# A shorter start and end of the trunk kernel: first norm folded into a diagonal matmul, column gains, split first weight load, split last store

A Trainium2 kernel in Tile, reviewed for correctness before it was run.

## The reference

~~~python
import math
import jax, jax.numpy as jnp
from jax import lax
import numpy as np
D_MODEL = 1024
BATCH = 1
SEQ = 256
DEPTH = 2
D_MIX = D_MODEL
SSD_INNER = D_MIX // 2
SSD_HEAD_DIM = 64
SSD_HEADS = SSD_INNER // SSD_HEAD_DIM
SSD_GROUPS = 2
SSD_STATE = 128
SSD_CONV = 4
SSD_CHUNK = 128
SSD_XBC = SSD_INNER + 2 * SSD_GROUPS * SSD_STATE
POOL_WIDTH = D_MIX // 4
POOL_GROUPS = 4
POOL_GROUP_DIM = POOL_WIDTH // POOL_GROUPS
ATTN_WIDTH = D_MIX - SSD_INNER - POOL_WIDTH
ATTN_HEAD_DIM = 64
ATTN_HEADS = ATTN_WIDTH // ATTN_HEAD_DIM
ROPE_DIM = ATTN_HEAD_DIM // 4
ROPE_THETA = 500000.0
MOBA_BLOCK = 256
MOBA_TOPK = 3
MOBA_QCHUNK = 64
D_FF = 2816
RMS_EPS = 1e-6
OFF_Z = 0
OFF_XBC = OFF_Z + SSD_INNER
OFF_DT = OFF_XBC + SSD_XBC
OFF_POOL = OFF_DT + SSD_HEADS
OFF_Q = OFF_POOL + POOL_WIDTH
OFF_K = OFF_Q + ATTN_WIDTH
OFF_V = OFF_K + ATTN_WIDTH
IN_COLS = OFF_V + ATTN_WIDTH
kernel_name = "hymba_ssd_pool_moba_macaron"
def _rmsnorm(x, g):
    x32 = x.astype(jnp.float32)
    y = x32 * lax.rsqrt(jnp.mean(x32 * x32, axis=-1, keepdims=True) + RMS_EPS)
    return y.astype(x.dtype) * g
def _swiglu(h, wg, wu, wd):
    return (jax.nn.silu(h @ wg) * (h @ wu)) @ wd
def _partial_rope(t, pos):
    half = ROPE_DIM // 2
    inv_freq = ROPE_THETA ** (-jnp.arange(0, ROPE_DIM, 2, dtype=jnp.float32) / ROPE_DIM)
    ang = pos[:, None] * inv_freq[None, :]
    cos = jnp.cos(ang)[None, :, None, :]
    sin = jnp.sin(ang)[None, :, None, :]
    t32 = t[..., :ROPE_DIM].astype(jnp.float32)
    x1, x2 = t32[..., :half], t32[..., half:]
    rot = jnp.concatenate([x1 * cos - x2 * sin, x2 * cos + x1 * sin], axis=-1).astype(t.dtype)
    return jnp.concatenate([rot, t[..., ROPE_DIM:]], axis=-1)
def _ssd_chunked(xdt, dA, Bm, Cm):
    b, S, H, P = xdt.shape
    G = SSD_GROUPS
    HG = H // G
    N = Bm.shape[-1]
    L = SSD_CHUNK
    nc = S // L
    x = xdt.reshape(b, nc, L, G, HG, P)
    a = dA.reshape(b, nc, L, G, HG).transpose(0, 3, 4, 1, 2)
    Bc = Bm.reshape(b, nc, L, G, N)
    Cc = Cm.reshape(b, nc, L, G, N)
    a_cs = jnp.cumsum(a, axis=-1)
    causal = jnp.tril(jnp.ones((L, L), dtype=bool))
    seg = jnp.exp(jnp.where(causal, a_cs[..., :, None] - a_cs[..., None, :], -jnp.inf))
    cb = jnp.einsum('bclgn,bcsgn->bgcls', Cc, Bc)
    y_diag = jnp.einsum('bgcls,bghcls,bcsghp->bclghp', cb, seg, x)
    decay_in = jnp.exp(a_cs[..., -1:] - a_cs)
    states = jnp.einsum('bclgn,bghcl,bclghp->bcghpn', Bc, decay_in, x)
    chunk_decay = jnp.exp(a_cs[..., -1])
    def step(h, inp):
        st, dec = inp
        return h * dec[..., None, None] + st, h
    h0 = jnp.zeros(states.shape[:1] + states.shape[2:], states.dtype)
    _, prev = lax.scan(step, h0, (jnp.moveaxis(states, 1, 0), jnp.moveaxis(chunk_decay, -1, 0)))
    prev = jnp.moveaxis(prev, 0, 1)
    y_off = jnp.einsum('bclgn,bcghpn,bghcl->bclghp', Cc, prev, jnp.exp(a_cs))
    return (y_diag + y_off).reshape(b, S, H, P)
def _ssd_mixer(z, xbc, dt_raw, conv_w, conv_b, dt_bias, a_log, d_skip, norm_g):
    b, S, C = xbc.shape
    xbc = lax.conv_general_dilated(
        xbc, conv_w[:, None, :], window_strides=(1,), padding=[(SSD_CONV - 1, 0)],
        dimension_numbers=('NWC', 'WIO', 'NWC'), feature_group_count=C)
    xbc = jax.nn.silu(xbc + conv_b)
    gn = SSD_GROUPS * SSD_STATE
    xs = xbc[..., :SSD_INNER].reshape(b, S, SSD_HEADS, SSD_HEAD_DIM)
    Bm = xbc[..., SSD_INNER:SSD_INNER + gn].reshape(b, S, SSD_GROUPS, SSD_STATE)
    Cm = xbc[..., SSD_INNER + gn:].reshape(b, S, SSD_GROUPS, SSD_STATE)
    dt = jax.nn.softplus((dt_raw + dt_bias).astype(jnp.float32))
    A = -jnp.exp(a_log.astype(jnp.float32))
    y = _ssd_chunked(xs * dt[..., None], dt * A, Bm, Cm)
    y = y + d_skip[:, None] * xs
    y = y.reshape(b, S, SSD_INNER).astype(z.dtype)
    return _rmsnorm(y * jax.nn.silu(z), norm_g)
def _pool_mixer(u, pool_w, pool_scale):
    S = u.shape[1]
    c = jnp.cumsum(u.astype(jnp.float32), axis=1)
    t = jnp.arange(1, S + 1, dtype=jnp.float32)
    outs = []
    for g in range(POOL_GROUPS):
        w = 2 ** (g + 1)
        sl = slice(g * POOL_GROUP_DIM, (g + 1) * POOL_GROUP_DIM)
        cg = c[..., sl]
        shifted = jnp.pad(cg, ((0, 0), (w, 0), (0, 0)))[:, :S]
        mean = (cg - shifted) / jnp.minimum(t, float(w))[None, :, None]
        outs.append(jnp.einsum('bsc,cd->bsd', (mean - u[..., sl]).astype(u.dtype), pool_w[g]))
    return jnp.concatenate(outs, axis=-1) * pool_scale
def _moba_attention(q, k, v):
    b, S, H, Dh = q.shape
    q = q.transpose(0, 2, 1, 3)
    k = k.transpose(0, 2, 1, 3)
    v = v.transpose(0, 2, 1, 3)
    nb = -(-S // MOBA_BLOCK)
    sp = nb * MOBA_BLOCK
    topk = min(MOBA_TOPK, nb)
    pad = ((0, 0), (0, 0), (0, sp - S), (0, 0))
    k_pad = jnp.pad(k, pad)
    v_pad = jnp.pad(v, pad)
    kb = k_pad.reshape(b, H, nb, MOBA_BLOCK, Dh)
    vb = v_pad.reshape(b, H, nb, MOBA_BLOCK, Dh)
    k_mean = jnp.mean(kb.astype(jnp.float32), axis=3)
    gate = jnp.einsum('bhsd,bhnd->bhsn', q.astype(jnp.float32), k_mean)
    q_blk = jnp.arange(S) // MOBA_BLOCK
    past = jnp.arange(nb)[None, :] < q_blk[:, None]
    gate = jnp.where(past, gate, -jnp.inf)
    _, sel = lax.top_k(gate, topk)
    sel_valid = sel < q_blk[None, None, :, None]
    nq = S // MOBA_QCHUNK
    def chunks(t):
        return jnp.moveaxis(t.reshape((b, H, nq, MOBA_QCHUNK) + t.shape[3:]), 2, 0)
    bidx = jnp.arange(b)[:, None, None, None]
    hidx = jnp.arange(H)[None, :, None, None]
    scale = Dh ** -0.5
    def attend(args):
        qi, si, vi, ci = args
        start = ci * MOBA_QCHUNK
        q_pos = start + jnp.arange(MOBA_QCHUNK)
        kg = kb[bidx, hidx, si]
        vg = vb[bidx, hidx, si]
        s_sel = jnp.einsum('bhqd,bhqkjd->bhqkj', qi, kg).astype(jnp.float32) * scale
        s_sel = jnp.where(vi[..., None], s_sel, -jnp.inf).reshape(b, H, MOBA_QCHUNK, topk * MOBA_BLOCK)
        own = (start // MOBA_BLOCK) * MOBA_BLOCK
        ko = lax.dynamic_slice_in_dim(k_pad, own, MOBA_BLOCK, axis=2)
        vo = lax.dynamic_slice_in_dim(v_pad, own, MOBA_BLOCK, axis=2)
        s_own = jnp.einsum('bhqd,bhjd->bhqj', qi, ko).astype(jnp.float32) * scale
        k_pos = own + jnp.arange(MOBA_BLOCK)
        s_own = jnp.where(k_pos[None, :] <= q_pos[:, None], s_own, -jnp.inf)
        p = jax.nn.softmax(jnp.concatenate([s_sel, s_own], axis=-1), axis=-1).astype(v.dtype)
        p_sel = p[..., :topk * MOBA_BLOCK].reshape(b, H, MOBA_QCHUNK, topk, MOBA_BLOCK)
        return (jnp.einsum('bhqkj,bhqkjd->bhqd', p_sel, vg)
                + jnp.einsum('bhqj,bhjd->bhqd', p[..., topk * MOBA_BLOCK:], vo))
    out = lax.map(attend, (chunks(q), chunks(sel), chunks(sel_valid), jnp.arange(nq)))
    out = jnp.moveaxis(out, 0, 2).reshape(b, H, S, Dh)
    return out.transpose(0, 2, 1, 3).reshape(b, S, H * Dh)
def _hybrid_mixer(h, w_in, conv_w, conv_b, dt_bias, a_log, d_skip, ssd_norm, pool_w, pool_scale, w_out):
    b, S, _ = h.shape
    proj = h @ w_in
    z = proj[..., OFF_Z:OFF_XBC]
    xbc = proj[..., OFF_XBC:OFF_DT]
    dt_raw = proj[..., OFF_DT:OFF_POOL]
    u = proj[..., OFF_POOL:OFF_Q]
    pos = jnp.arange(S, dtype=jnp.float32)
    q = _partial_rope(proj[..., OFF_Q:OFF_K].reshape(b, S, ATTN_HEADS, ATTN_HEAD_DIM), pos)
    k = _partial_rope(proj[..., OFF_K:OFF_V].reshape(b, S, ATTN_HEADS, ATTN_HEAD_DIM), pos)
    v = proj[..., OFF_V:IN_COLS].reshape(b, S, ATTN_HEADS, ATTN_HEAD_DIM)
    y_ssd = _ssd_mixer(z, xbc, dt_raw, conv_w, conv_b, dt_bias, a_log, d_skip, ssd_norm)
    y_pool = _pool_mixer(u, pool_w, pool_scale).astype(h.dtype)
    y_attn = _moba_attention(q, k, v)
    return jnp.concatenate([y_ssd, y_pool, y_attn], axis=-1) @ w_out
def setup_inputs(seed: int = 0) -> dict:
    key = jax.random.key(seed)
    ks = jax.random.split(key, 24)
    f32 = jnp.float32
    def nrm(k, shape, fan_in):
        return jax.random.normal(k, shape, f32) * fan_in ** -0.5
    def gain(k, shape):
        return 1.0 + 0.05 * jax.random.normal(k, shape, f32)
    u_dt = jax.random.uniform(ks[9], (DEPTH, SSD_HEADS), f32)
    dt0 = jnp.exp(u_dt * (math.log(0.1) - math.log(0.001)) + math.log(0.001))
    dt_bias = dt0 + jnp.log(-jnp.expm1(-dt0))
    a_log = jnp.log(jax.random.uniform(ks[10], (DEPTH, SSD_HEADS), f32, 1.0, 16.0))
    return {
        "x": jax.random.normal(ks[0], (BATCH, SEQ, D_MODEL), f32),
        "ff1_norm_pre": gain(ks[1], (DEPTH, D_MODEL)),
        "ff1_w_gate": nrm(ks[2], (DEPTH, D_MODEL, D_FF), D_MODEL),
        "ff1_w_up": nrm(ks[3], (DEPTH, D_MODEL, D_FF), D_MODEL),
        "ff1_w_down": nrm(ks[4], (DEPTH, D_FF, D_MODEL), D_FF),
        "ff1_norm_post": gain(ks[5], (DEPTH, D_MODEL)),
        "mix_norm_pre": gain(ks[6], (DEPTH, D_MODEL)),
        "w_in": nrm(ks[7], (DEPTH, D_MODEL, IN_COLS), D_MODEL),
        "conv_w": nrm(ks[8], (DEPTH, SSD_CONV, SSD_XBC), SSD_CONV),
        "conv_b": 0.01 * jax.random.normal(ks[11], (DEPTH, SSD_XBC), f32),
        "dt_bias": dt_bias,
        "a_log": a_log,
        "d_skip": gain(ks[12], (DEPTH, SSD_HEADS)),
        "ssd_norm": gain(ks[13], (DEPTH, SSD_INNER)),
        "pool_w": nrm(ks[14], (DEPTH, POOL_GROUPS, POOL_GROUP_DIM, POOL_GROUP_DIM), POOL_GROUP_DIM),
        "pool_scale": gain(ks[15], (DEPTH, POOL_WIDTH)),
        "w_out": nrm(ks[16], (DEPTH, D_MIX, D_MODEL), D_MIX),
        "mix_norm_post": gain(ks[17], (DEPTH, D_MODEL)),
        "ff2_norm_pre": gain(ks[18], (DEPTH, D_MODEL)),
        "ff2_w_gate": nrm(ks[19], (DEPTH, D_MODEL, D_FF), D_MODEL),
        "ff2_w_up": nrm(ks[20], (DEPTH, D_MODEL, D_FF), D_MODEL),
        "ff2_w_down": nrm(ks[21], (DEPTH, D_FF, D_MODEL), D_FF),
        "ff2_norm_post": gain(ks[22], (DEPTH, D_MODEL)),
    }
def reference(x, ff1_norm_pre, ff1_w_gate, ff1_w_up, ff1_w_down, ff1_norm_post,
              mix_norm_pre, w_in, conv_w, conv_b, dt_bias, a_log, d_skip, ssd_norm,
              pool_w, pool_scale, w_out, mix_norm_post,
              ff2_norm_pre, ff2_w_gate, ff2_w_up, ff2_w_down, ff2_norm_post):
    h = x
    for l in range(DEPTH):
        f = _swiglu(_rmsnorm(h, ff1_norm_pre[l]), ff1_w_gate[l], ff1_w_up[l], ff1_w_down[l])
        h = h + 0.5 * _rmsnorm(f, ff1_norm_post[l])
        m = _hybrid_mixer(_rmsnorm(h, mix_norm_pre[l]), w_in[l], conv_w[l], conv_b[l], dt_bias[l],
                          a_log[l], d_skip[l], ssd_norm[l], pool_w[l], pool_scale[l], w_out[l])
        h = h + _rmsnorm(m, mix_norm_post[l])
        f = _swiglu(_rmsnorm(h, ff2_norm_pre[l]), ff2_w_gate[l], ff2_w_up[l], ff2_w_down[l])
        h = h + 0.5 * _rmsnorm(f, ff2_norm_post[l])
    return h
_drawn_inputs = setup_inputs
def setup_inputs(seed=0):
    import zlib
    import numpy as np
    out = dict(_drawn_inputs(seed))
    spreads = {}
    factors = {'conv_b': 4.859}
    for name, (base, spread) in spreads.items():
        noise = np.random.default_rng([zlib.crc32(name.encode()), seed]).standard_normal(out[name].shape)
        drawn = base * np.exp(spread * noise) if base else spread * noise
        out[name] = __import__('jax').numpy.asarray(drawn.astype(out[name].dtype))
    for name, factor in factors.items():
        out[name] = (out[name] * factor).astype(out[name].dtype)
    return out
~~~

## The kernel before

This version passed the check below.

Parts that the change does not touch are left out, as marked.

~~~python
import math
import re
from contextlib import ExitStack
import numpy as np
import concourse.bass as bass
import concourse.tile as tile
from concourse import mybir
from concourse._compat import with_exitstack
F32 = mybir.dt.float32
F32R = mybir.dt.float32r
BF16 = mybir.dt.bfloat16
AF = mybir.ActivationFunctionType
ALU = mybir.AluOpType
AX = mybir.AxisListType
P = 128
D = 1024
S = 256
NT = S // P
DEPTH = 2
KD = D // P
FF = 2816
NU = FF // 256
HEADS = 8
EPS = 1e-6
UNIT = 2048
QDT = 264
PEKEY = 0
PAD, MORE, LATE, SOON = 300.0, 6000.0, 2000.0, 60000.0
TMP, NBUF = 14, 8
CLAIM = "wk".split()
SKIP = "t n".split()
RAW_BUFS = 6
PF, FINE = 2, 'g1 T1 g2'.split()
AHEAD = "".split()
ORDER = "g1 0 T1 g2 1 d u2 T2 d T3 T4".split()
SUMMED, LOADED = "T3", ((0, 0), (1, 0), (2, 0), (3, 0))
SPLIT_BUFS = 5
TAIL = 4
FIRST, QUADS, PAIRS = (0, 1), (2, 4, 6, 8), (10,)
FIVE, PAIR, WIDE = (0,) + QUADS, 10, ()
ORDERS = ("g1 P0 g2 x P1 T1 0 1 u2 T2 d T3 T4",
          "g1 0 T1 g2 1 d u2 T2 d T3 T4",
          "g1 0 T1 g2 1 d u2 T2 d T3 T4",
          "g1 0 T1 1 C0 g2 u2 D0 T2 T3 t0 T4 A0 B0 t1 C1 D1 A1 B1")
FINE5 = "g1 g2 T1".split()
LOW = ((), (), (), ())
PRODUCTS = "g1 g2 u2 T1 T2 T3 T4".split()
DVE_SUMS = "T1 T4".split()
C_ID, C_U, C_SGT, C_NEG, C_CNT, C_CS = 0, 128, 256, 384, 512, 1024
C_ALL = C_CS + 2 * 32
V_CW, V_CB, V_PS, V_PW = 0, 32, 40, 42
V_ALL = V_PW + 256
R_DTB, R_AL, R_DS, R_SN = 0, 8, 16, 24
R_ALL = R_SN + 512
GRAIN, LINE, BANKS = 8, 128, ("wk", "acc")
ENGINES = ("vector", "scalar", "tensor", "gpsimd", "sync")
LAG = {("scalar", "vector"): 33.0, ("scalar", "scalar"): 123.0, ("scalar", "gpsimd"): 80.0, ("vector", "scalar"): 33.0,
       ("vector", "vector"): 84.0, ("vector", "gpsimd"): 144.0, ("gpsimd", "gpsimd"): 84.0, ("gpsimd", "vector"): 34.0, ("gpsimd", "scalar"): 34.0,
       ("tensor", "vector"): 0.0, ("tensor", "scalar"): 0.0}
class View:
    def __init__(self, tile, steps, at, rows):
        self.tile, self.steps, self.at, self.rows = tile, steps, at, rows
    def _step(self, name, args, kw, at, rows=None):
        return View(self.tile, self.steps + ((name, args, kw),), at, rows or self.rows)
    def __getitem__(self, key):
        key = key if isinstance(key, tuple) else (key,)
        a, b, _ = key[0].indices(self.rows[1] - self.rows[0])
        return self._step("__getitem__", (key,), {}, self.at[key[1:]], (self.rows[0] + a, self.rows[0] + b))
    def rearrange(self, pattern, **size):
        left, right = (re.findall(r"\([^)]*\)|\w+", x)[1:] for x in pattern.split("->"))
        names = lambda side: [n for x in side for n in x.strip("()").split()]
        assert names(left) == names(right), pattern
        for x, n in zip(left, self.at.shape):
            inner = x.strip("()").split()
            known = math.prod(size[i] for i in inner if i in size)
# ... lines 76 to 79 left out
        given = {k: kw[k] for x in left if x[0] == "(" for k in x.strip("()").split()}
        return self._step("rearrange", (pattern,), given, self.at.reshape(shape))
    def bitcast(self, dtype):
        return self._step("bitcast", (dtype,), {}, self.at)
    def to_broadcast(self, shape):
        return self._step("to_broadcast", (shape,), {}, np.broadcast_to(self.at, shape[1:]))
    def place(self):
        x = self.tile.real
# ... lines 88 to 90 left out
    def cells(self):
        if self.tile.tag in BANKS:
            return 1
        m = 0
        for i in np.unique(self.at // GRAIN):
            m |= 1 << int(i)
        return m
# ... lines 98 to 101 left out
    @property
    def cols(self):
        return self.at.size
class Tile:
    def __init__(self, tag, shape, dtype):
        self.tag, self.shape, self.dtype, self.index = tag, shape, dtype, None
        self.real, self.uses, self.left, self.reads, self.writes, self.slot, self.end = None, 0, 0, [], [], None, 0.0
    def view(self):
        return View(self, (), np.arange(math.prod(self.shape[1:])).reshape(self.shape[1:]), (0, self.shape[0]))
class Op:
    __slots__ = ("n", "engine", "name", "args", "kw", "pre", "tiles", "late", "busy", "tail", "kind", "start", "rush")
class Queue:
    def __init__(self, plan, engine):
        self.plan, self.engine = plan, engine
    def __getattr__(self, name):
        return lambda *args, **kw: self.plan.add(self.engine, name, args, kw)
class Loads:
    def __init__(self):
# ... lines 120 to 140 left out
class Planner:
# ... lines 142 to 146 left out
    def tile(self, shape, dtype, tag):
        return Tile(tag, shape, dtype).view()
    def add(self, engine, name, args, kw):
        o = Op()
        o.n, o.engine, o.name, o.args, o.kw = len(self.ops), engine, name, args, kw
# ... lines 152 to 240 left out
    def arrange(self, target=None):
# ... lines 242 to 297 left out
        def pick(e):
# ... lines 299 to 304 left out
            if e != "tensor":
                for sx, x in best:
                    if sx > first + 20 and sx < s + o.busy and x.late < o.late:
                        if max(0.0, s + o.busy - x.late - idle) > max(0.0, sx + x.busy - late - idle):
                            late, s, o = x.late, sx, x
            return s, o
        choice = {}
        dirty = set(ENGINES)
        while len(order) < len(ops):
            for e in ENGINES:
                choice[e] = pick(e)
# ... lines 316 to 318 left out
            for t in o.tiles:
                if t.slot is None:
                    places[t.tag].sort()
                    t.slot = places[t.tag].pop(0)[1]
                    taken[t.tag].add(t.index)
                    while turn[t.tag] in taken[t.tag]:
# ... lines 325 to 331 left out
            if o.kind == "dma":
                done = loads.add(1, s + 2800, o.tail) + LATE if e == "gpsimd" else loads.add(0, s + 1500, o.tail) + 1500
            else:
                done = s + busy + o.tail
# ... lines 336 to 339 left out
            for q, g in post[o.n]:
                why = q.pre.get(o)
                if why is None:
                    continue
                r = done + LAG.get((e, q.engine), 55.0)
                if why == "ORDER":
                    r = s
                elif q.engine == e and o.kind != "dma":
                    r = done + LAG[e, e] if why == "RAW" and e != "tensor" else s
                ready[q.n] = max(ready[q.n], r)
                missing[q.n] -= 1
                if not missing[q.n]:
                    hand[q.engine].append(q)
            for t in o.tiles:
                if t.tag in BANKS and e != "tensor":
                    t.seen[e] = done + 55.0
                t.left -= 1
                t.end = max(t.end, done)
                if not t.left:
                    places[t.tag].append((t.end + 55.0, t.slot))
        self.order, self.total = order, max(free.values())
        return {o.n: o.start for o in ops if o.engine == "tensor"}
    def emit(self, nc, sbuf, tiny, psum):
        put = lambda x: x.place() if isinstance(x, View) else x
        for o in self.order:
            for t in o.tiles:
                if t.real is None:
                    n, size = math.prod(t.shape[1:]), mybir.dt.size(t.dtype)
                    small = n * size < 4 * LINE
                    pool = psum if t.tag in BANKS else tiny if small else sbuf
                    pad = 0 if small else -n % (LINE // size)
                    x = pool.tile([t.shape[0], n + pad], t.dtype, tag=t.tag, name=f"{t.tag}{t.index}", bufs=self.slots[t.tag])
# ... lines 372 to 374 left out
                    t.real = x
            getattr(getattr(nc, o.engine), o.name)(*map(put, o.args), **{k: put(v) for k, v in o.kw.items()})
class Weights:
    def __init__(self, nc):
        self.nc, self.units, self.raw, self.jobs, self.parts = nc, [], {}, [], {}
        self.loaded = self.split = 0
    def unit(self, src, cols=UNIT, add=()):
        self.units.append((src, cols, add))
        return len(self.units) - 1
    def job(self, unit, sum_of=None, free=(), pieces=1, add=(), low=False):
        self.jobs.append((unit, sum_of, free, pieces, add, low))
        return len(self.jobs) - 1
    def plan(self, src, cols=UNIT, pieces=1, low=False):
        u = self.unit(src, cols)
        return self.job(u, free=(u,), pieces=pieces, low=low)
    def load(self):
        i = self.loaded
        src, cols, add = self.units[i]
        t = self.nc.tile([P, KD * QDT], F32, "raw")
        self.nc.sync.dma_start(t[:, :cols], src)
        for x in add:
            self.nc.gpsimd.dma_start(t[:, :cols], x, accum_op=ALU.add)
        self.raw[i] = t
        self.loaded += 1
    def get(self, i):
        while i >= self.split:
            u, sum_of = self.jobs[self.split][:2]
            while max(u, *(sum_of[::2] if sum_of else (u,))) >= self.loaded:
                self.load()
            self.split_next()
        return self.parts[i]
    def split_next(self):
        i, nc = self.split, self.nc
        u, sum_of, free, pieces, add, low = self.jobs[i]
        cols, raw = self.units[u][1], self.raw[u]
        hi, lo = self.parts[i] = [nc.tile([P, KD * QDT], F32R, x) for x in ("hi", "lo")]
        step = cols // pieces
        for c in range(0, cols, step):
            s = slice(c, c + step)
            if sum_of:
                x, op, y = sum_of
                nc.vector.tensor_tensor(raw[:, s], self.raw[x][:, s], self.raw[y][:, s], op=op)
            nc.scalar.activation(hi[:, s], raw[:, s], AF.Copy)
            if low:
                nc.scalar.activation(lo[:, s], raw[:, s], AF.Copy, scale=-1.0)
            else:
                nc.vector.tensor_tensor(lo[:, s], raw[:, s], hi[:, s].bitcast(F32), op=ALU.subtract)
        if low:
            nc.gpsimd.dma_start(lo[:, :cols], self.units[u][0], accum_op=ALU.add)
        for v, src in add:
            nc.gpsimd.dma_start(self.raw[v][:, :cols], src, accum_op=ALU.add)
        for v in free:
            del self.raw[v]
# ... lines 428 to 431 left out
def hybrid_trunk_kernel(ctx: ExitStack, tc: tile.TileContext, a, out: bass.AP):
    slots = dict(raw=RAW_BUFS, hi=SPLIT_BUFS, lo=SPLIT_BUFS, t=TMP, n=NBUF, wk=4, acc=4)
    nc = Planner(slots)
    def keep(shape, dtype, name):
        slots[name] = 1
        return nc.tile(shape, dtype, name)
    def buf(dtype=F32, n=512, tag="t"):
        return nc.tile([P, n], dtype, tag)
    def tiny(n):
        slots[f"s{n}"] = 2 if n > 64 else 12
        return nc.tile([P, n], F32, f"s{n}")
    def bank(tag="wk"):
        return nc.tile([P, 512], F32, tag)
    def banks2():
        return [bank("acc"), bank("acc")]
    W = Weights(nc)
    h = keep([P, NT, D], F32, "h")
    nc.rush = True
    for t in range(NT):
        nc.sync.dma_start(h[:, t, :], a["x"][t * P : (t + 1) * P, :])
    grow = buf(tag="n")
    for i in range(2):
        nc.scalar.dma_start(grow[64 * i : 64 * i + 1], a["gains"][0, 0:1, i * 512 : (i + 1) * 512])
    nc.rush = False
    cst = keep([P, C_ALL], F32, "cst")
    ident = keep([P, P], F32, "ident")
    nc.gpsimd.memset(ident, 1.0)
    nc.gpsimd.affine_select(ident, ident, pattern=[[-1, P]], compare_op=ALU.is_equal, fill=0.0, base=0, channel_multiplier=1)
    upper = cst[:, C_U : C_U + P]
    after = cst[:, C_SGT : C_SGT + P]
    cnt = cst[:, C_CNT : C_CNT + 512]
    halfexp = keep([P, 1], F32, "halfexp")
    nc.gpsimd.memset(halfexp, -0.5)
    eps = keep([P, 1], F32, "eps")
    nc.gpsimd.memset(eps, EPS)
    after_r = keep([P, P], F32R, "after_r")
    ident_b, neg_b = (keep([P, P], BF16, f"b{i}") for i in range(2))
    zeros = buf(BF16, 512, "n")
    nc.vector.memset(zeros, 0.0)
    ones = buf(n=P, tag="n")
    nc.vector.memset(ones, 1.0)
    warm = bank()
    def heat(n, after=None):
        for _ in range(n):
            o = nc.tensor.matmul(warm, zeros[:, :P], zeros, start=True, stop=True)
            if after:
                o.pre.setdefault(after, "ORDER")
    heat(5)
    def more_constants():
        nc.sync.dma_start(cst, a["consts"])
        nc.scalar.activation(after_r, after, AF.Copy)
        nc.scalar.activation(ident_b, cst[:, C_ID : C_ID + P], AF.Copy)
        nc.scalar.activation(neg_b, cst[:, C_NEG : C_NEG + P], AF.Copy)
    gains = keep([P, 2, D], F32, "gains")
    xT = [keep([P, KD, S], F32R, f"xT{i}") for i in range(2)]
    def load_gain(which, l, n):
        row = a["gains"][l, n : n + 1, :]
        nc.sync.dma_start(gains[:, which, :], row.to_broadcast([P, D]))
    def split_into(dst, at, src_f32, vector=False):
        hi, lo = dst[0][at], dst[1][at]
        if vector:
            nc.vector.tensor_copy(hi, src_f32)
        else:
            nc.scalar.activation(hi, src_f32, AF.Copy)
        return nc.vector.tensor_tensor(lo, src_f32, hi.bitcast(F32), op=ALU.subtract)
    def rsqrt_sum(ssq, eps):
        v, r = tiny(1), tiny(1)
        nc.vector.tensor_scalar(v, ssq[0], eps, None, op0=ALU.add)
        for s in ssq[1:]:
            w = tiny(1)
            nc.scalar.activation(w, s, AF.Identity, bias=v)
            v = w
        nc.gpsimd.tensor_tensor(r, v, halfexp, op=ALU.pow)
        return r
    def square_sum(x, n, gain=1.0):
        junk, ssq = buf(BF16, 512, "n"), tiny(1)
        nc.scalar.activation(junk, x, AF.Square, scale=1.0 / (gain * math.sqrt(n)), accum_out=ssq)
        return ssq
    def post(t, f, gain, store=None):
        fg = [buf(tag="n"), buf(tag="n")]
        def scaled(i):
            nc.vector.tensor_tensor(fg[i], f[i], gains[:, 1, i * 512 : (i + 1) * 512], op=ALU.mult)
        ssq = [square_sum(f[0], D, gain)]
        scaled(0)
        ssq.append(square_sum(f[1], D, gain))
        r = rsqrt_sum(ssq, EPS / (gain * gain))
        scaled(1)
        for i in range(2):
            s = slice(i * 512, (i + 1) * 512)
            nc.vector.scalar_tensor_tensor(h[:, t, s], fg[i], r, h[:, t, s], op0=ALU.mult, op1=ALU.add)
            if store:
                store(t, s)
    def pre_scale(t, gain=None):
        if gain:
            junk, ssq, v, r = buf(BF16, D, "n"), tiny(1), tiny(1), tiny(1)
            nc.scalar.activation(junk, h[:, t, :], AF.Square, scale=1.0 / math.sqrt(D), accum_out=ssq)
            nc.scalar.activation(v, ssq, AF.Identity, bias=eps)
            nc.gpsimd.tensor_tensor(r, v, halfexp, op=ALU.pow)
        else:
            r = rsqrt_sum([square_sum(h[:, t, i * 512 : (i + 1) * 512], D) for i in range(2)], EPS)
        xn = [buf(tag="n"), buf(tag="n")]
        for i in range(2):
            s = slice(i * 512, (i + 1) * 512)
            nc.vector.scalar_tensor_tensor(xn[i], h[:, t, s], r, gain[i] if gain else gains[:, 0, s], op0=ALU.mult, op1=ALU.mult)
        return xn
    def flip(ps, parts):
        for k, x in enumerate(parts):
            nc.tensor.matmul(ps[:, k * P : (k + 1) * P], x, ident, start=k == 0, stop=True, is_transpose=True,
                             skip_group_check=k > 0)
    def pre_turn(t, xn, left=None, late=False, tag="wk", first=False):
        turned, lower = [], []
        for i in range(2):
            ps = bank(tag)
            flip(ps, [xn[i][:, k * P : (k + 1) * P] for k in range(4)])
            at = (slice(None), slice(4 * i, 4 * i + 4), slice(t * P, (t + 1) * P))
            lower.append(split_into(xT, at, ps.rearrange("p (k n) -> p k n", k=4), first and i == 0))
            turned.append(ps)
        def keep():
            for i in range(2):
                left[i] = buf()
                nc.scalar.activation(left[i], turned[i], AF.Copy).pre.setdefault(lower[i], "ORDER")
        if left is None:
            return
        if t == 0:
            keep()
            return lower
        def part(name, x):
            left[name] = (buf(F32R, tag="n"), buf(F32R, tag="n"))
            split_into(left[name], (slice(None), slice(None)), x)
            left[name] = [y.rearrange("p (k n) -> p k n", k=4) for y in left[name]]
        def sums():
            s1, s3 = buf(), buf()
            x11, x12 = left.pop(0), left.pop(1)
            nc.scalar.activation(s1, turned[1], AF.Copy)
            nc.vector.tensor_tensor(s1, turned[0], s1, op=ALU.subtract)
            part("S1", s1)
            nc.vector.tensor_tensor(s3, x11, turned[0], op=ALU.subtract)
            nc.vector.tensor_tensor(x11, s1, x11, op=ALU.subtract)
            part("S2", x11)
            part("S3", s3)
            nc.vector.tensor_tensor(x12, x12, x11, op=ALU.add)
            part("S4", x12)
            for i, (name, k, t_) in enumerate((("X11", 0, 0), ("X12", 4, 0), ("X22", 4, 1))):
                left[name] = [x[:, k : k + 4, t_ * P : (t_ + 1) * P] for x in xT]
        return sums if late else sums()
    def mm_feat(ps, u, c, x=xT, ncols=256):
        hi, lo = (w[:, : KD * ncols].rearrange("p (k n) -> p k n", k=KD) for w in W.get(u))
        s = slice(c, c + P)
        for i, (w, y) in enumerate(((hi, x[0]), (hi, x[1]), (lo, x[0]))):
            for k in range(KD):
                nc.tensor.matmul(ps, w[:, k, s], y[:, k, :], start=c == 0 and i == 0 and k == 0,
                                 stop=i == 2 and k == KD - 1, skip_group_check=c > 0)
    def mm_tok(ps, u, t, ncols=256):
        hi, lo = (w[:, : KD * ncols].rearrange("p (k n) -> p k n", k=KD) for w in W.get(u))
        s = slice(t * P, (t + 1) * P)
        for i, (x, w) in enumerate(((xT[0], hi), (xT[0], lo), (xT[1], hi))):
            for k in range(KD):
                nc.tensor.matmul(ps, x[:, k, s], w[:, k, :], start=i == 0 and k == 0, stop=i == 2 and k == KD - 1)
    def mm_quarter(ps, u, h, t, order=(0, 1, 2), last=True):
        hi, lo = (w[:, :UNIT].rearrange("p (k n) -> p k n", k=4) for w in W.get(u))
        x = [y[:, 4 * h : 4 * h + 4, t * P : (t + 1) * P] for y in xT]
        parts = [(k, i) for i in order for k in range(4)]
        for n, (k, i) in enumerate(parts):
            y, w = ((x[0], hi), (x[0], lo), (x[1], hi))[i]
            nc.tensor.matmul(ps, y[:, k, :], w[:, k, :], start=h == 0 and n == 0 and i == 0,
                             stop=h == 1 and n == len(parts) - 1 and last)
        if t == NT - 1 and last:
            W.done(u)
    def mm_half(ps, us, t):
        for h, u in enumerate(us):
            mm_quarter(ps, u, h, t)
    def mm_rows(acc, u, t, xs, first, last):
        hi, lo = (w[:, :UNIT].rearrange("p (j n) -> p j n", j=2) for w in W.get(u))
        xh, xl = xs[t]
        parts = [(j, i, b) for i in range(3) for j in range(2) for b in range(2)]
        if last:
            parts.sort(key=lambda p: p[2])
        for j, i, b in parts:
            x, w = ((xh, hi), (xl, hi), (xh, lo))[i]
            nc.tensor.matmul(acc[b], x[:, j, :], w[:, j, b * 512 : (b + 1) * 512],
                             start=first and j == 0 and i == 0, stop=last and j == 1 and i == 2)
    def plan_ffn(l, n):
        which = 2 * l + n - 1
# ... lines 615 to 620 left out
        def block(i, src, before):
            names = "g1 u1 g2 u2".split()
            S_ = dict(zip(names, (src[k] for k in range(4))))
            chain, sums, base = {"T1": "u1", "T2": "u2", "T4": "g2"}, {"T1": ("g1",), "T2": ("T1",), "T4": ("T2",)}, {}
            steps = [s for s in ORDER if s not in "01"]
            u, left = {}, list(before)
            def unit(k, key=None, add=()):
# ... lines 628 to 650 left out
            if "T3" not in AHEAD:
                n = [j[0] for j in jobs].index("T1")
                assert n < [j[0] for j in jobs].index("T3")
            for n, (s, k, y, z) in enumerate(jobs):
                for x in (k, y):
                    if x:
                        uses[x] = n
            made = {}
            order = "g1 T1 T2 T4".split()
            for n, (s, k, y, z) in enumerate(jobs):
                if s == "d":
                    if left:
                        down(left.pop(0))
                    continue
                for x in (k, y):
# ... lines 666 to 750 left out
    def ffn_first(t, p):
# ... lines 752 to 755 left out
        return hf
    def ffn_both(p, turned):
        ps = [[], []]
        for i in range(2):
# ... lines 760 to 799 left out
    def ffn_pair(i, p, turn):
# ... lines 801 to 809 left out
        return by_tile(hT)
    def product(ps, left, job, first):
        hi, lo = (w[:, :UNIT].rearrange("p (k n) -> p k n", k=4) for w in W.get(job))
        parts = [(k, i) for i in range(3) for k in range(4)]
# ... lines 814 to 818 left out
    def ffn_quad(i, p, left, turn, downs):
# ... lines 820 to 863 left out
        return [h0, h1]
    def ffn(l, n, p, gain, turned, left, next_left, before_next, last, later=None):
        acc = [None, None]
        hT = {}
# ... lines 868 to 920 left out
    def five_block(i, p, left, other, early):
# ... lines 922 to 966 left out
        return h
    def ffn_five(l, n, p, gain, turned, left, next_left, before_next, last, later=None):
        acc = [None, None]
        hT = {}
# ... lines 971 to 982 left out
        hf, before, todo, early = [None, None], [PAIR], [], {}
        def step(s, h, i):
            own = [i, i + 1]
            if s[0] == "P":
# ... lines 987 to 1028 left out
    def mixer(l, p, turned, next_left, before_next):
# ... lines 1030 to 1033 left out
        qk, v, dtr = [], [], keep([P, NT, HEADS], F32, "dtr")
        def first(t):
            pq, pkv = bank(), bank()
            last = t == NT - 1
# ... lines 1038 to 1177 left out
        for g in range(2):
            B_, C_ = conv["B"][:, g * 256 : (g + 1) * 256], conv["C"][:, g * 256 : (g + 1) * 256]
# ... lines 1180 to 1248 left out
        for pr in range(2):
            for j in range(2):
                hd = 2 * pr + j
                o = po[j * 64 : (j + 1) * 64, pr * 256 : (pr + 1) * 256]
                nc.tensor.matmul(o, v[0][:, hd * 64 : (hd + 1) * 64], pT0[j][:, pr * 256 : (pr + 1) * 256],
                                 start=True, stop=False)
                nc.tensor.matmul(o[:, P:], v[1][:, hd * 64 : (hd + 1) * 64],
                                 pT1[:, (2 * j + pr) * P : (2 * j + pr + 1) * P], start=False, stop=True)
        y_attn = by_tile(rows_out(po))
        def zed(t):
# ... lines 1259 to 1264 left out
        def by_head(o, x, sc):
            nc.vector.tensor_tensor(o.rearrange("p (g d) -> p g d", d=64), x.rearrange("p (g d) -> p g d", d=64),
                                    sc[:, :, None].to_broadcast([P, HEADS, 64]), op=ALU.mult)
            return o
        off = []
# ... lines 1270 to 1276 left out
        def carry():
            po = bank("acc")
            for g in range(2):
                s = slice(g * 256, (g + 1) * 256)
                nc.tensor.matmul(po[:, s], cbs[g][:, 1, :], off[0][:, s], start=True, stop=True)
            o = by_head(buf(), po, edge[:, 1, :])
            nc.vector.tensor_tensor(xD[1], xD[1], o, op=ALU.add)
        def scan(t):
            ps = bank()
            for hd in range(HEADS):
                s = slice(hd * 64, (hd + 1) * 64)
                n = hd % 4
                nc.tensor.matmul(ps[:, s], decay[t, hd // 4][:, n * P : (n + 1) * P], xdt[t][:, s], start=hd == 0, stop=True,
                                 skip_group_check=hd > 0)
            return ps
        y_ssd = [{}, {}]
        def gated(t, ps, sz):
            y = xD[t]
            nc.vector.tensor_tensor(y, ps, y, op=ALU.add)
            nc.vector.tensor_tensor(y, y, sz, op=ALU.mult)
            r = rsqrt_sum([square_sum(y, 512)], EPS)
            yn = buf()
            nc.vector.scalar_tensor_tensor(yn, y, r, row[:, R_SN : R_SN + 512], op0=ALU.mult, op1=ALU.mult)
# ... lines 1300 to 1312 left out
        for j in range(2):
            nc.tensor.matmul(pp[:, j * 256 : (j + 1) * 256], pw[:, j, :], d[:, j, :], start=True, stop=True)
        y_pool = by_tile(rows_out(pp, vec[:, V_PS : V_PS + 2]))
        y1 = scan(1)
        yn1 = gated(1, y1, sz1)
        acc = [banks2(), banks2()]
        mm_rows(acc[0], p["wa"], 0, y_attn, True, False)
        gated_turn(0, yn0)
        mm_rows(acc[0], p["wp"], 0, y_pool, False, False)
        mm_rows(acc[0], p["ws0"], 0, y_ssd[0], False, False)
        mm_rows(acc[0], p["ws1"], 0, y_ssd[1], False, True)
        gated_turn(1, yn1)
        post(0, acc[0], 1.0)
        xn0 = before_next(0)
        mm_rows(acc[1], p["wa"], 1, y_attn, True, False)
        W.done(p["wa"])
        mm_rows(acc[1], p["wp"], 1, y_pool, False, False)
        W.done(p["wp"])
        mm_rows(acc[1], p["ws0"], 1, y_ssd[0], False, False)
        W.done(p["ws0"])
        pre_turn(0, xn0, left=next_left)
        mm_rows(acc[1], p["ws1"], 1, y_ssd[1], False, True)
        W.done(p["ws1"])
        post(1, acc[1], 1.0)
        xn1 = before_next(1)
        return lambda: pre_turn(1, xn1, left=next_left)
    plans = []
    for l in range(DEPTH):
        plans.append(tuple((plan_five if 2 * l + n // 2 in WIDE else plan_ffn)(l, n) if n else plan_mix(l) for n in (1, 0, 2)))
    gain = banks2()
    for i in range(2):
        r = slice(64 * i, 64 * i + 1)
        lit = nc.tensor.matmul(gain[i], ones[r], grow[r], start=True, stop=True)
    heat(3, lit)
    nc.rush = True
    xn0 = pre_scale(0, gain)
    nc.rush = False
    left = {}
    lower = pre_turn(0, xn0, left=left, tag="acc", first=True)
    heat(5, [o for o in nc.ops if o.engine == "tensor"][-1])
    xn1 = pre_scale(1, gain)
    for o in nc.ops[-2:]:
        o.pre.update((x, "ORDER") for x in lower)
    turned = lambda: pre_turn(1, xn1, left=left, late=True, tag="acc")
    def later():
        more_constants()
        load_gain(1, 0, 1)
        load_gain(0, 0, 2)
    for l in range(DEPTH):
        def step(n):
            def f(t):
                r = pre_scale(t)
                if t == 1:
                    load_gain(1, l + n // 3, 2 * (n % 3) + 1)
                    if 3 * l + n + 1 < 3 * DEPTH:
                        load_gain(0, l + (n + 1) // 3, 2 * ((n + 1) % 3))
                return r
            return f
        def store(t, s):
            nc.sync.dma_start(out[t * P : (t + 1) * P, s], h[:, t, s])
        f1, mx, f2 = plans[l]
        end = l == DEPTH - 1
        turned = (ffn_five if 2 * l in WIDE else ffn)(l, 1, f1, 0.5, turned, left, None, step(1), False, None if l else later)
        left = {}
        turned = mixer(l, mx, turned, left, step(2))
        left, now = None if end else {}, left
        turned = (ffn_five if 2 * l + 1 in WIDE else ffn)(l, 2, f2, 0.5, turned, now, left, store if end else step(3), end)
    nc.arrange()
    sbuf = ctx.enter_context(tc.tile_pool(name="sbuf", bufs=1))
    small = ctx.enter_context(tc.tile_pool(name="small", bufs=1))
    psum = ctx.enter_context(tc.tile_pool(name="psum", bufs=1, space=bass.MemoryType.PSUM))
    with tc.manual_schedule():
        nc.emit(tc.nc, sbuf, small, psum)
def _constants():
    c = np.zeros((P, C_ALL), np.float32)
    i = np.arange(P)
    c[:, C_ID : C_ID + P] = np.eye(P)
    c[:, C_U : C_U + P] = i[:, None] <= i[None, :]
    c[:, C_SGT : C_SGT + P] = i[:, None] > i[None, :]
    c[:, C_NEG : C_NEG + P] = np.where(i[None, :] <= i[:, None], 0.0, -1e30)
    t = np.arange(1, S + 1, dtype=np.float32)
    for g in range(4):
        inv = np.float32(1.0) / np.minimum(t, np.float32(2 ** (g + 1)))
        c[(g % 2) * 64 : (g % 2) * 64 + 64, C_CNT + (g // 2) * S : C_CNT + (g // 2 + 1) * S] = inv[None, :]
    freq = np.float32(500000.0) ** (-np.arange(0, 16, 2, dtype=np.float32) / np.float32(16))
    ang = np.arange(S, dtype=np.float32)[:, None] * freq[None, :]
    for k in range(NT):
        c[:, C_CS + 16 * k : C_CS + 16 * k + 8] = np.cos(ang[k * P : (k + 1) * P])
        c[:, C_CS + 16 * k + 8 : C_CS + 16 * k + 16] = np.sin(ang[k * P : (k + 1) * P])
    return c
def _layout(inp):
    f = {k: np.asarray(v) for k, v in inp.items()}
    def cols(w):
        L, _, n = w.shape
        w = w.reshape(L, KD, P, n // 256, 256).transpose(0, 3, 2, 1, 4)
        return np.ascontiguousarray(w).reshape(L, n // 256, P, UNIT)
    def rows(w):
        L, n, _ = w.shape
        w = w.reshape(L, n // 256, 2, P, D).transpose(0, 1, 3, 2, 4)
        return np.ascontiguousarray(w).reshape(L, n // 256, P, UNIT)
    d = {"x": np.ascontiguousarray(f["x"].reshape(S, D)), "consts": _constants()}
    def half(x):
        return x.reshape(DEPTH, 2, 4, P, 512).transpose(0, 1, 3, 2, 4).reshape(DEPTH, 2, P, UNIT)
    def quads(g, u):
        q = []
        for i in FIVE:
            for h in range(2):
                for w in (g, u):
                    x = w[:, h * 512 : (h + 1) * 512, i * 256 : i * 256 + 512]
                    q.append(x.reshape(DEPTH, 4, P, 512).transpose(0, 2, 1, 3).reshape(DEPTH, P, UNIT))
        return np.stack(q, axis=1).reshape(DEPTH, len(FIVE), 4, P, UNIT)
    for n in (1, 2):
        g, u = f[f"ff{n}_w_gate"], f[f"ff{n}_w_up"]
        d[f"ff{n}_f"] = np.concatenate([half(g[:, :, :512]), half(u[:, :, :512])], axis=1)
        d[f"ff{n}_g"] = cols(g)[:, PAIRS]
        d[f"ff{n}_u"] = cols(u)[:, PAIRS]
        d[f"ff{n}_q"] = quads(g, u)
        d[f"ff{n}_d"] = rows(f[f"ff{n}_w_down"])
    w = f["w_in"]
    z, x, B, C, dt, u, q, k, v = np.split(w, np.cumsum([512, 512, 256, 256, 8, 256, 256, 256]), axis=2)
    qdt = np.concatenate([q, dt], axis=2).reshape(DEPTH, KD, P, QDT).transpose(0, 2, 1, 3)
    d["w_qdt"] = np.ascontiguousarray(qdt).reshape(DEPTH, P, KD * QDT)
    d["w_kvz"] = np.concatenate([half(np.concatenate([k, v], axis=2)), half(z)], axis=1)
    d["w_in"] = cols(np.concatenate([B, C, x, u], axis=2))
    w = f["w_out"]
    d["w_out"] = rows(np.concatenate([w[:, 768:], w[:, 512:768], w[:, :512]], axis=1))
    d["gains"] = np.stack([f["ff1_norm_pre"], f["ff1_norm_post"], f["mix_norm_pre"], f["mix_norm_post"],
                           f["ff2_norm_pre"], f["ff2_norm_post"]], axis=1)
    vec = np.zeros((DEPTH, P, V_ALL), np.float32)
    cw = f["conv_w"].reshape(DEPTH, 4, 8, P).transpose(0, 3, 2, 1)
    vec[:, :, V_CW : V_CW + 32] = cw.reshape(DEPTH, P, 32)
    vec[:, :, V_CB : V_CB + 8] = f["conv_b"].reshape(DEPTH, 8, P).transpose(0, 2, 1)
    vec[:, :, V_PS : V_PS + 2] = f["pool_scale"].reshape(DEPTH, 2, P).transpose(0, 2, 1)
    for g in range(4):
        r, j = (g % 2) * 64, g // 2
        vec[:, r : r + 64, V_PW + j * P + r : V_PW + j * P + r + 64] = f["pool_w"][:, g]
    d["vec"] = vec
    d["row"] = np.concatenate([f["dt_bias"], f["a_log"], f["d_skip"], f["ssd_norm"]], axis=1)
    return d
def kernel(**inputs):
    import concourse.bacc as _bacc
    import concourse.tile as _tile
    from concourse.bass_utils import run_bass_kernel_spmd as _run
    nc = _bacc.Bacc("TRN2", target_bir_lowering=False, num_devices=1, dynamic_dma_scratch_size=1024)
    arrays, aps = {}, {}
    for name, x in _layout(inputs).items():
        x = np.ascontiguousarray(x)
        arrays[f"in_{name}"] = x
        aps[name] = nc.dram_tensor(f"in_{name}", x.shape, mybir.dt.from_np(x.dtype), kind="ExternalInput").ap()
    out = nc.dram_tensor("out_0", (S, D), F32, kind="ExternalOutput").ap()
    with _tile.TileContext(nc) as tc:
        hybrid_trunk_kernel(tc, aps, out)
    r = _run(nc, [arrays], core_ids=[0])
    return r.results[0]["out_0"].reshape(1, S, D)
~~~

## The change

The change shortens the kernel's head and tail. The first RMSNorm no longer scales, multiplies by the gain and then transposes: each 128-column piece of `h` is multiplied on the PE by a diagonal matrix of the row scales, which transposes and scales at once, and the gain is applied afterwards per partition from `gcol`. The first weight unit arrives in two halves so that its split can begin earlier. The last output tile is finished and stored in smaller pieces over two queues, and the warm-up matmul counts are retuned.

~~~diff
--- before.py
+++ after.py
@@ -25,9 +25,9 @@
 UNIT = 2048
 QDT = 264
 PEKEY = 0
 PAD, MORE, LATE, SOON = 300.0, 6000.0, 2000.0, 60000.0
-TMP, NBUF = 14, 8
+TMP, NBUF, WARM, AGAIN = 14, 8, 11, 2
 CLAIM = "wk".split()
 SKIP = "t n".split()
 RAW_BUFS = 6
 PF, FINE = 2, 'g1 T1 g2'.split()
@@ -390,9 +390,11 @@
     def load(self):
         i = self.loaded
         src, cols, add = self.units[i]
         t = self.nc.tile([P, KD * QDT], F32, "raw")
-        self.nc.sync.dma_start(t[:, :cols], src)
+        step = cols if i else cols // 2
+        for c in range(0, cols, step):
+            self.nc.sync.dma_start(t[:, c : c + step], src[:, c : c + step])
         for x in add:
             self.nc.gpsimd.dma_start(t[:, :cols], x, accum_op=ALU.add)
         self.raw[i] = t
         self.loaded += 1
@@ -448,11 +450,10 @@
     h = keep([P, NT, D], F32, "h")
     nc.rush = True
     for t in range(NT):
         nc.sync.dma_start(h[:, t, :], a["x"][t * P : (t + 1) * P, :])
-    grow = buf(tag="n")
-    for i in range(2):
-        nc.scalar.dma_start(grow[64 * i : 64 * i + 1], a["gains"][0, 0:1, i * 512 : (i + 1) * 512])
+    gcol = keep([P, KD], F32, "gcol")
+    nc.scalar.dma_start(gcol, a["gcol"])
     nc.rush = False
     cst = keep([P, C_ALL], F32, "cst")
     ident = keep([P, P], F32, "ident")
     nc.gpsimd.memset(ident, 1.0)
@@ -467,17 +468,15 @@
     after_r = keep([P, P], F32R, "after_r")
     ident_b, neg_b = (keep([P, P], BF16, f"b{i}") for i in range(2))
     zeros = buf(BF16, 512, "n")
     nc.vector.memset(zeros, 0.0)
-    ones = buf(n=P, tag="n")
-    nc.vector.memset(ones, 1.0)
     warm = bank()
     def heat(n, after=None):
         for _ in range(n):
             o = nc.tensor.matmul(warm, zeros[:, :P], zeros, start=True, stop=True)
             if after:
                 o.pre.setdefault(after, "ORDER")
-    heat(5)
+    heat(WARM)
     def more_constants():
         nc.sync.dma_start(cst, a["consts"])
         nc.scalar.activation(after_r, after, AF.Copy)
         nc.scalar.activation(ident_b, cst[:, C_ID : C_ID + P], AF.Copy)
@@ -486,21 +485,21 @@
     xT = [keep([P, KD, S], F32R, f"xT{i}") for i in range(2)]
     def load_gain(which, l, n):
         row = a["gains"][l, n : n + 1, :]
         nc.sync.dma_start(gains[:, which, :], row.to_broadcast([P, D]))
-    def split_into(dst, at, src_f32, vector=False):
+    def split_into(dst, at, src_f32):
         hi, lo = dst[0][at], dst[1][at]
-        if vector:
-            nc.vector.tensor_copy(hi, src_f32)
-        else:
-            nc.scalar.activation(hi, src_f32, AF.Copy)
+        nc.scalar.activation(hi, src_f32, AF.Copy)
         return nc.vector.tensor_tensor(lo, src_f32, hi.bitcast(F32), op=ALU.subtract)
-    def rsqrt_sum(ssq, eps):
+    def rsqrt_sum(ssq, eps, last=False):
         v, r = tiny(1), tiny(1)
         nc.vector.tensor_scalar(v, ssq[0], eps, None, op0=ALU.add)
         for s in ssq[1:]:
             w = tiny(1)
-            nc.scalar.activation(w, s, AF.Identity, bias=v)
+            if last:
+                nc.vector.tensor_scalar(w, s, v, None, op0=ALU.add)
+            else:
+                nc.scalar.activation(w, s, AF.Identity, bias=v)
             v = w
         nc.gpsimd.tensor_tensor(r, v, halfexp, op=ALU.pow)
         return r
     def square_sum(x, n, gain=1.0):
@@ -513,39 +512,82 @@
             nc.vector.tensor_tensor(fg[i], f[i], gains[:, 1, i * 512 : (i + 1) * 512], op=ALU.mult)
         ssq = [square_sum(f[0], D, gain)]
         scaled(0)
         ssq.append(square_sum(f[1], D, gain))
-        r = rsqrt_sum(ssq, EPS / (gain * gain))
+        end = store and t == NT - 1
+        r = rsqrt_sum(ssq, EPS / (gain * gain), end)
         scaled(1)
-        for i in range(2):
-            s = slice(i * 512, (i + 1) * 512)
-            nc.vector.scalar_tensor_tensor(h[:, t, s], fg[i], r, h[:, t, s], op0=ALU.mult, op1=ALU.add)
+        for a, b in ((0, 512), (512, 768), (768, 1024)) if end else ((0, 512), (512, 1024)):
+            i, s = a // 512, slice(a, b)
+            nc.vector.scalar_tensor_tensor(h[:, t, s], fg[i][:, a - 512 * i : b - 512 * i], r, h[:, t, s], op0=ALU.mult, op1=ALU.add)
             if store:
-                store(t, s)
-    def pre_scale(t, gain=None):
-        if gain:
-            junk, ssq, v, r = buf(BF16, D, "n"), tiny(1), tiny(1), tiny(1)
+                store(t, s, nc.scalar if end and b == D else nc.sync)
+    def first_scale(t):
+        junk, ssq, v, r = buf(BF16, D, "n"), tiny(1), tiny(1), tiny(1)
+        if t == 0:
+            nc.vector.tensor_tensor_reduce(junk, h[:, t, :], h[:, t, :], 1.0 / D, EPS, op0=ALU.mult, op1=ALU.add, accum_out=v)
+        else:
             nc.scalar.activation(junk, h[:, t, :], AF.Square, scale=1.0 / math.sqrt(D), accum_out=ssq)
             nc.scalar.activation(v, ssq, AF.Identity, bias=eps)
-            nc.gpsimd.tensor_tensor(r, v, halfexp, op=ALU.pow)
-        else:
-            r = rsqrt_sum([square_sum(h[:, t, i * 512 : (i + 1) * 512], D) for i in range(2)], EPS)
+        nc.gpsimd.tensor_tensor(r, v, halfexp, op=ALU.pow)
+        diag = buf(n=P, tag="n")
+        nc.vector.tensor_scalar(diag, ident, r, None, op0=ALU.mult)
+        return diag
+    def first_turn(t, diag, left):
+        flat = []
+        for i in range(2):
+            ps = bank("acc")
+            for k in range(4):
+                c = (4 * i + k) * P
+                nc.rush = t == 1
+                nc.tensor.matmul(ps[:, k * P : (k + 1) * P], h[:, t, c : c + P], diag, start=k == 0, stop=True, skip_group_check=k > 0)
+            nc.rush = False
+            x = buf()
+            nc.vector.tensor_tensor(x.rearrange("p (k n) -> p k n", k=4), ps.rearrange("p (k n) -> p k n", k=4),
+                                    gcol[:, 4 * i : 4 * i + 4, None].to_broadcast([P, 4, P]), op=ALU.mult)
+            split_into(xT, (slice(None), slice(4 * i, 4 * i + 4), slice(t * P, (t + 1) * P)), x.rearrange("p (k n) -> p k n", k=4))
+            flat.append(x)
+        if t == 0:
+            left[0], left[1] = flat
+            return None
+        def sums():
+            s1, s3 = buf(), buf()
+            x11, x12 = left.pop(0), left.pop(1)
+            nc.vector.tensor_tensor(s1, flat[0], flat[1], op=ALU.subtract)
+            left_sums(left, s1, s3, x11, x12, flat[0])
+        return sums
+    def pre_scale(t):
+        r = rsqrt_sum([square_sum(h[:, t, i * 512 : (i + 1) * 512], D) for i in range(2)], EPS)
         xn = [buf(tag="n"), buf(tag="n")]
         for i in range(2):
             s = slice(i * 512, (i + 1) * 512)
-            nc.vector.scalar_tensor_tensor(xn[i], h[:, t, s], r, gain[i] if gain else gains[:, 0, s], op0=ALU.mult, op1=ALU.mult)
+            nc.vector.scalar_tensor_tensor(xn[i], h[:, t, s], r, gains[:, 0, s], op0=ALU.mult, op1=ALU.mult)
         return xn
+    def left_sums(left, s1, s3, x11, x12, x21):
+        def part(name, x):
+            left[name] = (buf(F32R, tag="n"), buf(F32R, tag="n"))
+            split_into(left[name], (slice(None), slice(None)), x)
+            left[name] = [y.rearrange("p (k n) -> p k n", k=4) for y in left[name]]
+        part("S1", s1)
+        nc.vector.tensor_tensor(s3, x11, x21, op=ALU.subtract)
+        nc.vector.tensor_tensor(x11, s1, x11, op=ALU.subtract)
+        part("S2", x11)
+        part("S3", s3)
+        nc.vector.tensor_tensor(x12, x12, x11, op=ALU.add)
+        part("S4", x12)
+        for name, k, t in (("X11", 0, 0), ("X12", 4, 0), ("X22", 4, 1)):
+            left[name] = [x[:, k : k + 4, t * P : (t + 1) * P] for x in xT]
     def flip(ps, parts):
         for k, x in enumerate(parts):
             nc.tensor.matmul(ps[:, k * P : (k + 1) * P], x, ident, start=k == 0, stop=True, is_transpose=True,
                              skip_group_check=k > 0)
-    def pre_turn(t, xn, left=None, late=False, tag="wk", first=False):
+    def pre_turn(t, xn, left=None, tag="wk"):
         turned, lower = [], []
         for i in range(2):
             ps = bank(tag)
             flip(ps, [xn[i][:, k * P : (k + 1) * P] for k in range(4)])
             at = (slice(None), slice(4 * i, 4 * i + 4), slice(t * P, (t + 1) * P))
-            lower.append(split_into(xT, at, ps.rearrange("p (k n) -> p k n", k=4), first and i == 0))
+            lower.append(split_into(xT, at, ps.rearrange("p (k n) -> p k n", k=4)))
             turned.append(ps)
         def keep():
             for i in range(2):
                 left[i] = buf()
@@ -554,27 +596,15 @@
             return
         if t == 0:
             keep()
             return lower
-        def part(name, x):
-            left[name] = (buf(F32R, tag="n"), buf(F32R, tag="n"))
-            split_into(left[name], (slice(None), slice(None)), x)
-            left[name] = [y.rearrange("p (k n) -> p k n", k=4) for y in left[name]]
         def sums():
             s1, s3 = buf(), buf()
             x11, x12 = left.pop(0), left.pop(1)
             nc.scalar.activation(s1, turned[1], AF.Copy)
             nc.vector.tensor_tensor(s1, turned[0], s1, op=ALU.subtract)
-            part("S1", s1)
-            nc.vector.tensor_tensor(s3, x11, turned[0], op=ALU.subtract)
-            nc.vector.tensor_tensor(x11, s1, x11, op=ALU.subtract)
-            part("S2", x11)
-            part("S3", s3)
-            nc.vector.tensor_tensor(x12, x12, x11, op=ALU.add)
-            part("S4", x12)
-            for i, (name, k, t_) in enumerate((("X11", 0, 0), ("X12", 4, 0), ("X22", 4, 1))):
-                left[name] = [x[:, k : k + 4, t_ * P : (t_ + 1) * P] for x in xT]
-        return sums if late else sums()
+            left_sums(left, s1, s3, x11, x12, turned[0])
+        sums()
     def mm_feat(ps, u, c, x=xT, ncols=256):
         hi, lo = (w[:, : KD * ncols].rearrange("p (k n) -> p k n", k=KD) for w in W.get(u))
         s = slice(c, c + P)
         for i, (w, y) in enumerate(((hi, x[0]), (hi, x[1]), (lo, x[0]))):
@@ -1338,23 +1368,16 @@
         return lambda: pre_turn(1, xn1, left=next_left)
     plans = []
     for l in range(DEPTH):
         plans.append(tuple((plan_five if 2 * l + n // 2 in WIDE else plan_ffn)(l, n) if n else plan_mix(l) for n in (1, 0, 2)))
-    gain = banks2()
-    for i in range(2):
-        r = slice(64 * i, 64 * i + 1)
-        lit = nc.tensor.matmul(gain[i], ones[r], grow[r], start=True, stop=True)
-    heat(3, lit)
     nc.rush = True
-    xn0 = pre_scale(0, gain)
+    diag = first_scale(0)
     nc.rush = False
     left = {}
-    lower = pre_turn(0, xn0, left=left, tag="acc", first=True)
-    heat(5, [o for o in nc.ops if o.engine == "tensor"][-1])
-    xn1 = pre_scale(1, gain)
-    for o in nc.ops[-2:]:
-        o.pre.update((x, "ORDER") for x in lower)
-    turned = lambda: pre_turn(1, xn1, left=left, late=True, tag="acc")
+    first_turn(0, diag, left)
+    heat(AGAIN, [o for o in nc.ops if o.engine == "tensor"][-1])
+    diag = first_scale(1)
+    turned = lambda: first_turn(1, diag, left)
     def later():
         more_constants()
         load_gain(1, 0, 1)
         load_gain(0, 0, 2)
@@ -1367,10 +1390,10 @@
                     if 3 * l + n + 1 < 3 * DEPTH:
                         load_gain(0, l + (n + 1) // 3, 2 * ((n + 1) % 3))
                 return r
             return f
-        def store(t, s):
-            nc.sync.dma_start(out[t * P : (t + 1) * P, s], h[:, t, s])
+        def store(t, s, queue):
+            queue.dma_start(out[t * P : (t + 1) * P, s], h[:, t, s])
         f1, mx, f2 = plans[l]
         end = l == DEPTH - 1
         turned = (ffn_five if 2 * l in WIDE else ffn)(l, 1, f1, 0.5, turned, left, None, step(1), False, None if l else later)
         left = {}
@@ -1435,8 +1458,9 @@
     d["w_kvz"] = np.concatenate([half(np.concatenate([k, v], axis=2)), half(z)], axis=1)
     d["w_in"] = cols(np.concatenate([B, C, x, u], axis=2))
     w = f["w_out"]
     d["w_out"] = rows(np.concatenate([w[:, 768:], w[:, 512:768], w[:, :512]], axis=1))
+    d["gcol"] = np.ascontiguousarray(f["ff1_norm_pre"][0].reshape(KD, P).T)
     d["gains"] = np.stack([f["ff1_norm_pre"], f["ff1_norm_post"], f["mix_norm_pre"], f["mix_norm_post"],
                            f["ff2_norm_pre"], f["ff2_norm_post"]], axis=1)
     vec = np.zeros((DEPTH, P, V_ALL), np.float32)
     cw = f["conv_w"].reshape(DEPTH, 4, 8, P).transpose(0, 3, 2, 1)
~~~

## The check

The check is the build for the chip, then a run in the instruction-level simulator with its race detector on. The run must end, and the outputs must be finite and agree with the reference within bounds. The ways it can end:

A. it passes
B. a data race: two accesses to the same memory (SBUF, PSUM or DRAM) that nothing orders, a PSUM bank conflict among them
C. a semaphore race: a wait that different increments can meet, or an increment or clear that is not ordered with a wait and can change what the wait sees
D. deadlock or hang: instructions wait on each other for ever, whether the build finds the cycle, the simulator stops, or the run times out
E. NaN or inf turns up in an output or on the way
F. wrong values: finite, but they differ from the reference by more than the check allows
G. a read of memory that was never written or still holds another tile's data, or an access out of bounds
H. the build refuses the kernel: no space, an operand or instruction that the hardware rules do not allow, or a check of the builder such as low-precision accumulation
I. the chip stops the program with an error

## The review, before the run

**First norm, values.** `matmul(ps[...], h[:, t, c : c + P], diag, ...)` gives out[f, n] = sum over p of h[p, f]·diag[p, n] = h[n, f]·r[n], the transposed scaled row. `gcol` is `reshape(KD, P).T`, so gcol[p, j] = g[128j + p]. Bank i, piece k holds features 128(4i+k)+p and reads column 4i+k through `gcol[:, 4 * i : 4 * i + 4, None].to_broadcast([P, 4, P])`. The indices agree. `View` handles the `None` as it already does in `by_head`.

**PSUM bits.** Four fp32 matmuls fill one bank with `start=k == 0`. The first clears the bank's bits; the others meet clear bits in their own columns and overwrite, as the Trainium skill's PSUM page describes. `scan` already does this with real matmuls. `cells()` returns 1 for bank tags, so a bank is one conflict unit and k = 0 should stay first.

**PSUM slots.** The two `gain` banks are gone. `first_turn` takes two `acc` banks per tile out of four. Vector reads each once into `x`, so the t = 1 banks are free sooner than when `sums` read them.

**SBUF slots, tag `n` (8).** `grow` and `ones` go; `diag` comes twice. S1 to S4 need all 8 slots, but S1, S2 and S4 depend on both `flat` tiles and hence on the second `diag` being consumed. `zeros` ends with `heat(AGAIN, ...)`, whose order edge points at an earlier matmul. No cycle.

**SBUF slots, tag `t` (14).** The t = 1 turn now holds left[0], left[1], flat[0], flat[1], s1 and s3: six, where there were four. The remaining eight serve the early FFN. `flat` waits on nothing that needs FFN results. The hidden FFN usage prevents an exact peak.

**Space.** The only new SBUF is `gcol`, 32 bytes per partition in the small pool. The kernel is tightly packed, so this is a small risk.

**`left_sums`.** The same five subtractions and additions in the same order, with `flat[0]` for `turned[0]`; s1 is flat[0] − flat[1] as before. `first_turn(1)` still returns `sums` for late use. `pre_turn` at t = 1 still returns None.

**Row scale for t = 0.** This deserves the least trust: `tensor_tensor_reduce(junk, h[:, t, :], h[:, t, :], 1.0 / D, EPS, ..., accum_out=v)`. Read as product times scale, summed from EPS, it gives mean(h²) + EPS, exactly what the pow needs. The t = 1 path gets the same from Square plus the `eps` bias. The instruction is new to the visible code: the builder must accept the positional scale and initial value and the bf16 scratch output, and the planner must count `accum_out` as a write. Square activations already use a bf16 junk with fp32 `accum_out`, which supports both. The two inputs share a start quadrant, so the cross-quadrant hazard on the skill's VectorE page does not arise.

**First load.** `step = cols if i else cols // 2` gives two DMAs covering 0..1023 and 1024..2047 when the first unit is 2048 wide. Other units keep one full-width DMA. Readers depend on the columns they touch.

**Tail.** The pieces (0,512), (512,768), (768,1024) use fg[0][0:512], fg[1][0:256] and fg[1][256:512], covering each column once. The loop variable `a` is local to `post`, which does not use the input dictionary. The two queues write disjoint parts of `out`, and Tile makes each DMA wait for its vector write. In `rsqrt_sum(..., last)` the add uses `v` as a [P,1] scalar, equal to Identity with bias.

**Initialisation.** `ident`, `halfexp`, `eps`, `zeros` and `gcol` all have writers before their readers.

**Signatures.** `split_into` loses `vector`, `pre_turn` loses `late` and `first`, `store` gains a queue. All visible calls match; an unseen call with an old argument would stop the build.

Chances: A 0.86, B 0.01, C 0.005, D 0.03, E 0.005, F 0.02, G 0.01, H 0.055, I 0.005.

Forecast: A

## The result

The version passed the check. It also gave the right result on a Trainium2 chip.

## Why

The run settles the outcome: the build accepted the kernel, the race detector found nothing, and the values agreed in the simulator and on the chip. What follows explains the riskiest places from the printed code. Each slip named is not run.

**Diagonal matmul.** `nc.tensor.matmul(ps[:, k * P : (k + 1) * P], h[:, t, c : c + P], diag, ...)` contracts over tokens. With diagonal `diag`, the output at (f, n) is h[n, f]·r[n], which is the scaled transpose. Swapping the operands would give scaled but untransposed rows, of the same shape.

The matmul sums all 128 tokens, each off-diagonal one times zero. A NaN in any token of `h` would therefore spread to every column of that feature. The code avoids this because the `x` loads fill all of `h`, and `ident` is filled by `memset` and `affine_select`.

**Start flags.** The four pieces of a bank use disjoint columns, and only k = 0 has `start=True`. The Trainium skill's PSUM page says that this clears the bank's bits, so the other three overwrite. With no start at all, the products could be added to old contents. A start on every piece would do no harm here, since nothing accumulates.

**Gain.** `gcol` is `reshape(KD, P).T`, and bank i reads columns 4i to 4i+3, matching features 128(4i+k)+p. A plain `reshape(P, KD)` has the same shape but would pair most features with the wrong gain.

**A tile that now has two roles.** Earlier, `left[i]` was a separate copy of PSUM. Now `left[0], left[1] = flat` hands on the very tiles that `split_into` reads. `left_sums` later writes them in place: `nc.vector.tensor_tensor(x11, s1, x11, op=ALU.subtract)` and the same for `x12`.

The Scalar copy that made `hi` must have read the tile before Vector overwrites it. All of these go through planner views of one tile, and emission goes through Tile. Tile tracks write-after-read and places the semaphores. The operation order also holds: `s3` reads `x11` before it is overwritten, and `x21`, which is `flat[0]` of tile 1, is only read.

**Row scale.** For t = 0, `tensor_tensor_reduce(..., 1.0 / D, EPS, ..., accum_out=v)` supplies the mean square. The agreement supports the scale: without 1/D, r would be about 32 times too small for half the tokens.

The agreement says little about the seed. The mean square of the drawn `x` is near 1, so losing EPS would change r by about half a part in a million.

**Removed order edges.** The old `o.pre.update((x, "ORDER") for x in lower)` is gone. In the printed lines of `arrange` an ORDER edge makes one instruction start no earlier than another in the plan, so as far as they show it carried scheduling and not data safety.

**Tail.** The three column ranges cover 0 to 1024 once. The last store goes on the Scalar queue, but no store on Sync writes those columns of those rows of `out`. An overlapping range would have added the scaled `fg` to the shared columns of `h` twice, since the update of `h` is in place.

**Not settled.** The peak use of the 14 `t` and 8 `n` slots depends on lines left out; the pass shows only that the planned order fits. The printed code does not show how the planner builds its dependency edges. No timing is shown, so the gain in speed is open.

## On a chip

A simulator pass leaves open how the hardware rounds the fp32 diagonal product and the row sum; the reported chip run, which gave the right result, shows that this did no harm for the inputs it used. Whether `WARM` and `AGAIN` keep the PE out of its half-rate clock, described on the skill's TensorE page, is a question of speed that neither result shows.

## The review in hindsight

The forecast was right. The deciding steps were the index check of the diagonal product against `gcol` and the reading of `tensor_tensor_reduce` as a scaled sum from EPS. The review marked that instruction as the least trusted place, and the build and both runs accepted it.

There are real flaws. "The same five subtractions and additions in the same order" miscounts: `left_sums` and its caller perform four, for `s1`, `s3`, `x11` and `x12`, apart from those inside `split_into`.

That sentence also passed over a new memory hazard there. `left[0], left[1] = flat` makes the tile updated in place the same tile that `split_into` reads, where a separate copy stood before. The removed ORDER edges were not discussed. Nor was it noted that the contraction mixes all tokens of a tile, so that every row of `h` must be finite.

The review's reading of the seed as EPS was conditional and fits what the pow needs, but the pass does not confirm it, since a lost EPS would hardly change the values.

## What to carry to other kernels

When a change drops a copy and hands on the original tile, list every reader of that tile and check that each is ordered before the later in-place write. When a scaled transpose becomes a matmul with a diagonal, check which operand is stationary, the layout of any per-partition gain, and that every contracted row is written and finite. When several separate matmul groups share a PSUM bank and its 32-partition quadrants, and the later ones carry no start flag and, as here, are to overwrite because they meet clear bits, check that the first one issued there carries the start flag, that it writes every quadrant the later ones write, and that the groups' columns are disjoint. Agreement with a reference does not prove a term, such as a small epsilon, that the bounds cannot see.
